# A change to a kernel

A Trainium2 kernel in Tile. Each change is traced through the code before it is run; then its result is given, and at the end why.

## The inputs

From the reference program:

~~~python
D_MODEL = 1024
BATCH = 1
SEQ = 1024
DEPTH = 2
N_MIXERS = 2
N_META = 16
Q_BLOCK = 128
META_PAD = Q_BLOCK - N_META
EPS = 1e-6
NEG_BIG = -1e30
CONV_EXPAND = 2
CONV_WIDTH = CONV_EXPAND * D_MODEL
CONV_KERNEL = 31
CONV_IN = 3 * CONV_WIDTH
DIFF_HEADS = 8
DIFF_HEAD_DIM = D_MODEL // DIFF_HEADS // 2
DIFF_V_DIM = 2 * DIFF_HEAD_DIM
DIFF_QK_WIDTH = 2 * DIFF_HEADS * DIFF_HEAD_DIM
DIFF_WIDTH = DIFF_HEADS * DIFF_V_DIM
DIFF_IN = 2 * DIFF_QK_WIDTH + 2 * DIFF_WIDTH
N_CONV_LAYERS = (DEPTH + 1) // 2
N_ATTN_LAYERS = DEPTH // 2
kernel_name = "interleaved_conformer_conv_diff_attention_trunk"
_drawn_inputs = setup_inputs
def setup_inputs(seed: int = 0) -> dict:
    key = jax.random.key(seed)
    ks = jax.random.split(key, 20)
    f32 = jnp.float32
    nrm = lambda k, shape, s: jax.random.normal(k, shape, f32) * s
    return {
        "x": nrm(ks[0], (BATCH, SEQ, D_MODEL), 1.0),
        "meta_tokens": nrm(ks[1], (N_META, D_MODEL), 1.0),
        "norm_gain": 1.0 + nrm(ks[2], (DEPTH, D_MODEL), 0.02),
        "final_norm_gain": 1.0 + nrm(ks[3], (D_MODEL,), 0.02),
        "conv_w_in": nrm(ks[4], (N_CONV_LAYERS, D_MODEL, CONV_IN), D_MODEL ** -0.5),
        "conv_dw_kernel": nrm(ks[5], (N_CONV_LAYERS, CONV_KERNEL, CONV_WIDTH), CONV_KERNEL ** -0.5),
        "conv_dw_bias": nrm(ks[6], (N_CONV_LAYERS, CONV_WIDTH), 0.01),
        "conv_ln_gain": 1.0 + nrm(ks[7], (N_CONV_LAYERS, CONV_WIDTH), 0.02),
        "conv_ln_bias": nrm(ks[8], (N_CONV_LAYERS, CONV_WIDTH), 0.01),
        "conv_w_out": nrm(ks[9], (N_CONV_LAYERS, CONV_WIDTH, D_MODEL), CONV_WIDTH ** -0.5),
        "attn_w_in": nrm(ks[10], (N_ATTN_LAYERS, D_MODEL, DIFF_IN), D_MODEL ** -0.5),
        "attn_lambda_q1": nrm(ks[11], (N_ATTN_LAYERS, DIFF_HEAD_DIM), 0.1),
        "attn_lambda_k1": nrm(ks[12], (N_ATTN_LAYERS, DIFF_HEAD_DIM), 0.1),
        "attn_lambda_q2": nrm(ks[13], (N_ATTN_LAYERS, DIFF_HEAD_DIM), 0.1),
        "attn_lambda_k2": nrm(ks[14], (N_ATTN_LAYERS, DIFF_HEAD_DIM), 0.1),
        "attn_subln_gain": 1.0 + nrm(ks[15], (N_ATTN_LAYERS, DIFF_V_DIM), 0.02),
        "attn_w_out": nrm(ks[16], (N_ATTN_LAYERS, DIFF_WIDTH, D_MODEL), DIFF_WIDTH ** -0.5),
    }
def setup_inputs(seed=0):
    import zlib
    import numpy as np
    out = dict(_drawn_inputs(seed))
    spreads = {}
    factors = {'norm_gain': 3.007,
     'final_norm_gain': 3.0,
     'conv_dw_bias': 7.074,
     'conv_ln_gain': 5.862,
     'conv_ln_bias': 8.0,
     'attn_lambda_k1': 2.695,
     'attn_lambda_q2': 2.694,
     'attn_lambda_k2': 4.03,
     'attn_subln_gain': 8.0}
    for name, (base, spread) in spreads.items():
        noise = np.random.default_rng([zlib.crc32(name.encode()), seed]).standard_normal(out[name].shape)
        drawn = base * np.exp(spread * noise) if base else spread * noise
        out[name] = __import__('jax').numpy.asarray(drawn.astype(out[name].dtype))
    for name, factor in factors.items():
        out[name] = (out[name] * factor).astype(out[name].dtype)
    return out
~~~

## The kernel

This version passes the check below. Parts that the changes do not touch are left out, as marked.

~~~python
import math
from contextlib import ExitStack
from itertools import zip_longest
import numpy as np
import concourse.bass as bass
import concourse.tile as tile
from concourse import mybir
from concourse._compat import with_exitstack
from concourse.masks import make_identity
F32 = mybir.dt.float32
F32R = mybir.dt.float32r
AF = mybir.ActivationFunctionType
ALU = mybir.AluOpType
PSUM = bass.MemoryType.PSUM
DRAM = bass.MemoryType.DRAM
P = 128
D = 1024
SEQ = 1024
META = 16
T = SEQ + META
KD = D // P
CW = 2048
CT = CW // P
TAPS = 31
HEADS = 8
HD = 64
EPS = 1e-6
LAMBDA_INIT = 0.8 - 0.6 * math.exp(-0.3 * 1)
BIG = 1e30
CH = [(0, 348), (348, 346), (694, 346)]
BANK = [(0, 512), (512, 512), (1024, 16)]
EV = (TAPS + 1) // 2
HT = T // 2
PAD = (TAPS - 1) // 2
POOL_C = 4
ZPAT = "0101010101010000"
AHEAD = 1
TLS = True
VR = 2
NSC = 3
WENG = "GGG"
KL = "G"
YL = "V"
WP = 800
HP = 500
ZP = 0
PSC = ()
LOOK = 5
YM = (5, 7, 11, 13, 15, 19, 23)
SE = "V"
NPART = 7
WARM = 8
WARM_P = 0
SQE = "AVAVAVAV_AAAAAAAA_AAAAAAAA"
SUE = "VPVPVPVP_GGGGGGGG_VGVGVGVG"
LOV = [(0, 2, 4, 6)] * 3
SR = "G"
SOE = "V"
SOH = 4
AGATE = [(7, 0)] * 3 + [(7, 1)] * 4
AQ = "GGGGGGG"
DIR0 = (False, False, False)
DIR1 = True
LOU = "VGVVVGVV_VVVVVVVG_VVVVVVVG"
GE = ("GV", "VG")
WL = "GG"
SP_R = 200
ORDER = "u0_t0_p0_u1_t1_p1_u2_t2_p2_s0_s1_s2"
FC = [(512, 256), (768, 256)]
HXM = 6
WB = 2
NP = 100
FWENG = "GV"
TAHEAD = 1
NORM0 = 1
NORM_D = 0
OUT0 = [(), (), (0,), (1, 5), (2,), (3, 6), (4,), (7,)]
POOL_0 = 3
LASTW = "GGVVVVVV"
POOL_F = 3
CWE = "VVVV"
FADD = "GVGVGVGV"
CP = 0
ZDQ = 1
STW = (3 * CT + 2,)
LNZ = 13
LN1 = 3
GREL = (6, 7)
LG = (1, 4, 7, 10, 13)
LAG = 3
RE = "GGGGGGGG"
RP = [(3, 0), (2, 0), (3, 1), (2, 1), (3, 2), (2, 2), (3, 3), (2, 3)]
OK = [(range(8), ())] * 2 + [(range(4), range(4, 8), (), ())] * 5
PRODUCTS = [
    (("+10", "+11"), ("+00",), ("+10", "-11")),
    (("+00", "+01"), ("+11",), ("-00", "+01")),
    (("+00",), ("+01", "-11"), ("+01", "+11")),
    (("+11",), ("+10", "-00"), ("+00", "+10")),
    (("+00", "+11"), ("+00", "+11"), ("+00", "+11")),
    (("+10", "-00"), ("+00", "+01"), ("+11",)),
    (("+01", "-11"), ("+10", "+11"), ("+00",)),
]
@with_exitstack
def trunk(
    ctx: ExitStack,
    tc: tile.TileContext,
    xt: bass.AP,
    xn: bass.AP,
    conv_in: bass.AP,
    conv_out: bass.AP,
    attn_in: bass.AP,
    attn_out: bass.AP,
# ... lines 113 to 118 left out
):
    nc = tc.nc
    V, A, G, PE, SP = nc.vector, nc.scalar, nc.gpsimd, nc.tensor, nc.sync
    gp = ctx.enter_context(tc.tile_pool(name="gp", bufs=1))
    dr = ctx.enter_context(tc.tile_pool(name="dr", bufs=1, space=DRAM))
    psg = ctx.enter_context(tc.tile_pool(name="pj", bufs=1, space=PSUM))
    def hn(name, shape=(P, 2, T), dt=F32R, last=False):
        return gp.tile(list(shape), dt, tag="hx" if last else "hn", name=name, bufs=1 if last else 7)
    def stage(n, name, dt=F32):
        return gp.tile([P, T], dt, tag=f"st{n % 2}", name=name, bufs=1)
    def proj(name):
        return psg.tile([P, 512], F32, tag="proj", name=name, bufs=2)
    def trans(name):
        return psg.tile([P, 512], F32, tag="trans", name=name, bufs=2)
    turn = [0]
    def mm(name):
        turn[0] += 1
        return (proj if turn[0] % 2 else trans)(name)
    scratch = []
    def small(name, w, bufs=4):
        return scratch[-1].tile([P, w], F32, tag="sm", name=name, bufs=bufs)
    ones = gp.tile([P, P], F32, name="ones")
    V.memset(ones, 1.0)
    ident = gp.tile([P, P], F32, name="ident")
    make_identity(nc, ident)
    zero = gp.tile([P, 1], F32, name="zero")
    V.memset(zero, 0.0)
    eps = gp.tile([P, 1], F32, name="eps")
    V.memset(eps, EPS)
    mod = gp.tile([P, KD, 3], F32, name="mod")
    sub_g = gp.tile([P, 1], F32, name="sub_g")
    def lo_part(eng, out_, full, hi):
        return eng.tensor_tensor(out=out_, in0=full, in1=hi, op=ALU.subtract)
    class Weights:
        def __init__(self, order, ahead, staged):
            self.staged, self.kept = staged, {}
            self.order, self.ahead, self.done, self.ready = order, ahead, 0, []
        def prepare(self):
            if self.done == len(self.order):
                return
            n = self.done
            src, eng, *rest = self.order[n]
            self.done += 1
            wf = gp.tile([P, KD, P], F32, tag="wf", name=f"wf{n}", bufs=2)
            SP.dma_start(out=wf, in_=src)
            if rest:
                for q in range(2):
                    ks = slice(4 * q, 4 * q + 4)
                    t = small(f"wo{n}_{q}", w=512).rearrange("p (k c) -> p k c", c=P)
                    SP.dma_start(out=t, in_=rest[0][:, ks])
                    WADD.tensor_tensor(out=wf[:, ks], in0=wf[:, ks], in1=t, op=rest[1])
            if n < 2:
                for q in range(2):
                    ks = slice(4 * q, 4 * q + 4)
                    (V if GE[n][q] == "V" else G).tensor_tensor(
                        out=wf[:, ks], in0=wf[:, ks], in1=mod[:, ks, 0:1].to_broadcast([P, 4, P]), op=ALU.mult
                    )
            keep = self.kept.get(n - len(self.order))
            if keep:
                wh, wl = keep()
            elif n in self.staged:
                wh, wl = stage(0, f"wh{n}", F32R), scratch[-1].tile([P, T], F32R, tag="vr", name=f"wl{n}", bufs=VR)
                wh, wl = [t[:, :D].rearrange("p (k c) -> p k c", c=P) for t in (wh, wl)]
            else:
                wh = gp.tile([P, KD, P], F32R, tag="wh", name=f"wh{n}", bufs=WB)
                wl = gp.tile([P, KD, P], F32R, tag="wl", name=f"wl{n}", bufs=WB)
            A.activation(out=wh, in_=wf, func=AF.Copy)
            lo_part(eng, wl, wf, wh.bitcast(F32))
            self.ready.append((wh, wl))
        def fill(self):
            while len(self.ready) <= self.ahead and self.done < len(self.order):
                self.prepare()
        def get(self):
            self.fill()
            return self.ready.pop(0)
    def passes(o, wh, wl, mh, ml, start=True, stop=True):
        n = len(wh)
        tot = 3 * n
        i = 0
        for a, b in ((wh, mh), (wh, ml), (wl, mh)):
            for k in range(n):
                PE.matmul(o, a[k], b[k], start=start and i == 0, stop=stop and i == tot - 1)
                i += 1
    def rstd_from(sumps, r, scale, c0, w, tmp=None, direct=False):
        x, t = tmp or (small("rs_x", w=w), small("rs_t", w=w))
        r = r[:, c0 : c0 + w]
        if not direct:
            V.tensor_scalar(out=x, in0=sumps, scalar1=scale, scalar2=EPS, op0=ALU.mult, op1=ALU.add)
            return row_rstd(x, r, t)
        A.activation(out=t, in_=sumps, func=AF.Ln, scale=scale, bias=eps)
        e = A.activation(out=r, in_=t, func=AF.Exp, scale=-0.5).ins
        V.tensor_scalar(out=x, in0=sumps, scalar1=scale, scalar2=EPS, op0=ALU.mult, op1=ALU.add)
        newton(x, r)
        return e
    def row_rstd(x, r, t=None):
        e = first_rstd(x, r, t)
        newton(x, r)
        return e
    def first_rstd(x, r, t=None):
        t = r if t is None else t
        A.activation(out=t, in_=x, func=AF.Ln)
        return A.activation(out=r, in_=t, func=AF.Exp, scale=-0.5).ins
    def newton(x, r):
        V.tensor_tensor(out=x, in0=x, in1=r, op=ALU.mult)
        V.scalar_tensor_tensor(out=x, in0=x, scalar=-0.5, in1=r, op0=ALU.mult, op1=ALU.mult)
        V.scalar_tensor_tensor(out=r, in0=x, scalar=1.5, in1=r, op0=ALU.add, op1=ALU.mult)
    def project(w, hh, hl, bank, chunks, release=False):
        wh, wl = w
        if release:
            os = [bank(ci) for ci in range(len(chunks))]
            for k in range(KD):
                for o, (c0, n) in zip(os, chunks):
# ... lines 231 to 234 left out
                    )
            for o, (c0, n) in zip(os, chunks):
                yield c0, n, o[:, :n]
            return
        for ci, (c0, n) in enumerate(chunks):
            o = bank(ci)
            passes(
                o[:, :n],
                [wh[:, k] for k in range(KD)],
                [wl[:, k] for k in range(KD)],
                [hh[k][:, c0 : c0 + n] for k in range(KD)],
                [hl[k][:, c0 : c0 + n] for k in range(KD)],
            )
            yield c0, n, o[:, :n]
    SMALL = {"V": V, "G": G}
    h1_d = dr.tile([KD, P, T], F32, name="h1_d")
    hsum = gp.tile([P, T], F32, name="hsum")
    z_after, z = [], 0
    for c in str(ZPAT).strip('z'):
        z_after.append(list(range(z, z + int(c, 16))))
        z += int(c, 16)
    z_after[-1] += range(z, CT)
    conv_weights = []
    FW = [V if c == "V" else G for c in FWENG]
    W3 = [V if c == "V" else G for c in WENG]
    for i in range(CT):
        conv_weights += [(conv_in[CT + i], V if i or WL[0] == "V" else G), (conv_in[i], V if i or WL[1] == "V" else G)]
        conv_weights += [(conv_in[2 * CT + z], V) for z in z_after[i]]
    WADD = G
    def quarter(pair, row, col):
        return conv_out[2 * pair + row, :, KD * col : KD * (col + 1)]
    for terms, _, _ in PRODUCTS:
        for pair in range(KD // 2):
            a, *b = [quarter(pair, int(t[-2]), int(t[-1])) for t in terms]
            eng = V if CWE[pair] == "V" else G
            conv_weights.append((a, eng, b[0], ALU.add if terms[1][0] == "+" else ALU.subtract) if b else (a, eng))
    conv_weights += [(attn_in[24], V), (attn_in[0], G), (attn_in[8], G)]
    for h in range(1, HEADS):
        conv_weights += [(attn_in[h], W3[0]), (attn_in[8 + h], W3[1]), (attn_in[24 + h], W3[2])]
    conv_weights += [(attn_out[m], FW[0]) for m in range(NPART)]
    conv_weights.append((attn_out[:, :, HEADS - 1, :].rearrange("m p c -> p m c"), FW[0]))
    conv_weights += [(attn_out[m], FW[0]) for m in range(NPART, KD)]
    conv_weights += [(attn_out[m], V if LASTW[m] == "V" else G) for m in range(KD)]
    weights = Weights(conv_weights, AHEAD, STW)
    with ExitStack() as st0:
        sb = st0.enter_context(tc.tile_pool(name="sb0", bufs=1))
        ps = st0.enter_context(tc.tile_pool(name="ps0", bufs=1, space=PSUM))
        scratch.append(sb)
        def big(name, dt=F32):
            return sb.tile([P, T], dt, tag="big", name=name, bufs=16)
        def buf(tag, name, dt=F32, bufs=2):
            return sb.tile([P, T], dt, tag=tag, name=name, bufs=bufs)
        def pair(name):
            return ps.tile([P, 1024], F32, tag="eo", name=name, bufs=2)
        def chunk_sums(name, terms):
            two = [pair(f"{name}_{j}") for j in range(2)]
            acc = [two[ci // 2][:, 512 * (ci % 2) : 512 * (ci % 2) + w] for ci, (_, w) in enumerate(CH)]
            for n, (t, last) in enumerate(terms):
                for ci, (c0, w) in enumerate(CH):
                    with tc.high_priority(offset=WP):
                        PE.matmul(acc[ci], ones, t[:, c0 : c0 + w], start=n == 0, stop=last)
            return acc
        chn = sb.tile([P, CT, TAPS + 3], F32, name="chn")
        x_t = [big(f"x{k}") for k in range(KD)]
        hp = [hn(f"hp{k}", last=k == KD - 1) for k in range(KD)]
        hh, hl = [t[:, 0] for t in hp], [t[:, 1] for t in hp]
        with tc.high_priority(offset=-WARM_P):
# ... lines 302 to 310 left out
        def load(ci):
            c0, w = CH[ci]
            cs = slice(c0, c0 + w)
            for k in range(KD):
                (A if ci == 0 and k % 2 else SP).dma_start(out=x_t[k][:, cs], in_=xt[k, :, cs])
# ... lines 316 to 333 left out
                        (V if e == "V" else G).tensor_tensor(out=sq, in0=sq, in1=tot[e], op=ALU.add)
# ... lines 335 to 339 left out
        def unscaled(ci):
            c0, w = CH[ci]
            cs = slice(c0, c0 + w)
            for k in range(KD):
                A.activation(out=hh[k][:, cs], in_=x_t[k][:, cs], func=AF.Copy)
                e = V if LOU.split("_")[ci][k] == "V" else G
                lo_part(e, hl[k][:, cs], x_t[k][:, cs], hh[k][:, cs].bitcast(F32))
        def scaled(ci):
            c0, w = CH[ci]
            cs = slice(c0, c0 + w)
            for k in range(KD):
                t = x_t[k][:, cs]
                V.scalar_tensor_tensor(
                    out=t, in0=t, scalar=mod[:, k, 0:1], in1=n0_r[:, cs], op0=ALU.mult, op1=ALU.mult
                )
                A.activation(out=hh[k][:, cs], in_=t, func=AF.Copy)
                lo_part(V if k in LOV[ci] else G, hl[k][:, cs], t, hh[k][:, cs].bitcast(F32))
        def first_strips(ci):
            for n, (kind, w_) in enumerate((("g", gw), ("u", uw))):
                o = last_pair[:, 512 * n : 512 * n + 512] if ci == 2 else mm(f"{kind}0_{ci}")
                (gates0, ups0)[n].extend(project(w_, hh, hl, lambda _: o, CH[ci : ci + 1]))
        gates0, ups0 = [], []
        SP.dma_start(out=mod, in_=model)
# ... lines 363 to 373 left out
        SP.dma_start(out=chn, in_=chan)
        SP.dma_start(out=sub_g, in_=subln)
        sz_d = dr.tile([2, CT, P, HT], F32, name="sz_d")
        QT = HT // 2
        def part(t, n):
            return t.rearrange("p (two s) -> p two s", two=2)[:, :, n * QT : n * QT + QT]
        ZQ = A if ZDQ else SP
        z_silu = []
        def z_gate(i):
            s = stage(i, f"sz{i}")
            with tc.high_priority(offset=WP):
                w_ = weights.get()
            zs = project(w_, hh, hl, lambda ci: mm(f"z{i}_{ci}"), CH, i == CT - 1)
            for c0, w, o in zs:
                A.activation(out=s[:, c0 : c0 + w], in_=o, func=AF.Copy)
            z_silu.append(A.activation(out=s, in_=s, func=AF.Silu).ins)
            for n in range(2):
                ZQ.dma_start(out=sz_d[n, i].rearrange("p (two s) -> p two s", two=2), in_=part(s, n))
        wc = sb.tile([P, CT, EV], F32, name="wc")
        V.tensor_copy(out=wc[:, :, 0:1], in_=chn[:, :, 0:1])
        V.tensor_tensor(out=wc[:, :, 1:EV], in0=chn[:, :, 2:TAPS:2], in1=chn[:, :, 1 : TAPS - 1 : 2], op=ALU.add)
        def odd_even(c0, w):
            for par in range(2):
                lo, hi = max(c0, par * HT), min(c0 + w, (par + 1) * HT)
                if hi > lo:
                    yield par, lo - par * HT, hi - par * HT, lo - c0, hi - c0
        v_t = []
        for i in range(CT):
            vr = sb.tile([P, 2, PAD + HT], F32, tag="vr", name=f"vr{i}", bufs=VR)
            with tc.high_priority(offset=HP):
                V.memset(vr[:, :, :PAD], 0.0)
                if i:
                    gw, uw = weights.get(), weights.get()
            gates = project(gw, hh, hl, lambda ci: mm(f"g{i}_{ci}"), CH) if i else gates0
            ups = project(uw, hh, hl, lambda ci: mm(f"u{i}_{ci}"), CH) if i else ups0
            with tc.high_priority(offset=HP):
                for ci, ((c0, w, o), (_, _, u)) in enumerate(zip(gates, ups)):
                    s = small(f"sig{i}", w=w)
                    if i == 0 and f"u{ci}" not in ORDER:
                        with tc.issue_after(last_exp):
                            A.activation(out=s, in_=o, func=AF.Sigmoid)
                    elif i:
                        A.activation(out=s, in_=o, func=AF.Sigmoid)
                    else:
                        r = n0_r[:, c0 : c0 + w]
                        V.tensor_tensor(out=s, in0=o, in1=r, op=ALU.mult)
                        with tc.issue_after(last_exp):
                            A.activation(out=s, in_=s, func=AF.Sigmoid)
                        (V if SR == "V" else G).tensor_tensor(out=s, in0=s, in1=r, op=ALU.mult)
                    for par, s0, s1, o0, o1 in odd_even(c0, w):
                        V.tensor_tensor(
                            out=vr[:, par, PAD + s0 : PAD + s1], in0=u[:, o0:o1], in1=s[:, o0:o1], op=ALU.mult
                        )
            xs = sb.tile([P, PAD + HT], F32, tag="xs", name=f"xs{i}", bufs=2)
            V.tensor_tensor(out=xs, in0=vr[:, 0], in1=vr[:, 1], op=ALU.add)
            def tap(k):
                return chn[:, i, k : k + 1]
            def ctap(k):
                return wc[:, i, k : k + 1]
            bias = tap(TAPS)
            pb = sb.tile([P, 2, HT + 1], F32, tag="pa", name=f"pb{i}", bufs=2)
            odd, cp = pb[:, 0], pb[:, 1, :HT]
            jobs = [(odd, vr[:, 1, a : a + HT + 1], tap(2 * a + 1), a == 0) for a in range(EV - 1)]
            jobs += [(cp, xs[:, a : a + HT], ctap(a), a == 0) for a in range(POOL_C)]
            pr = None
            for n, (dst, src, w, first) in enumerate(jobs):
                if first:
                    A.activation(out=dst, in_=src, func=AF.Copy, scale=w)
                    continue
                if pr is None:
                    pr, half = sb.tile([P, 2, HT + 1], F32, tag="row", name=f"pr{i}_{n}", bufs=2), 0
                else:
                    half = 1
                d = pr[:, half, : dst.shape[-1]]
                A.activation(out=d, in_=src, func=AF.Copy, scale=w)
                G.tensor_tensor(out=dst, in0=d, in1=dst, op=ALU.add)
                if half:
                    pr = None
            if POOL_C:
                G.tensor_tensor(out=cp, in0=odd[:, 1:], in1=cp, op=ALU.subtract)
            ev, co = pair(f"ev{i}")[:, :HT], pair(f"od{i}")[:, :HT]
            ev_jobs = [(ev, vr[:, 0, a : a + HT], tap(2 * a), a == 0) for a in range(EV)]
            co_jobs = [(co, xs[:, a : a + HT], ctap(a), a == POOL_C) for a in range(POOL_C, EV)]
# ... lines 457 to 475 left out
        for (c0, w), o in zip(CH, chunk_sums("mean_ps", [(hsum, True)])):
# ... lines 477 to 488 left out
        HK = CT // 2
        ln_r, lx = buf("row", "ln_r"), buf("vr", "ln_x")
        with tc.issue_after(*z_silu[LNZ : LNZ + 1]):
            A.preload_act_table_set("natural_log_exp_and_others")
        with tc.high_priority(offset=WP):
            for n in range(2):
                acc = pair(f"var_ps{n}").rearrange("p (two c) -> p two c", two=2)[:, :, :QT]
                for j, t in enumerate((sq_sum[G], sq_sum[V])):
                    for par in range(2):
                        PE.matmul(acc[:, par], ones, part(t, n)[:, par], start=j == 0, stop=j == 1)
                x = part(lx, n)
                V.tensor_scalar(out=x, in0=acc, scalar1=1.0 / CW, scalar2=EPS, op0=ALU.mult, op1=ALU.add)
                first_rstd(x, part(ln_r, n))
                if n == 0:
                    newton(x, part(ln_r, n))
        done = []
        def nat(t):
            return t.rearrange("p (s two) -> p two s", two=2)
        def y_part(k, n, last):
            i = k
            if k % 2 == 0:
                szr.append(sb.tile([P, 2, 2, QT], F32, tag="pa", name=f"szr{k}_{n}", bufs=2))
                with tc.issue_after(*loads[-1:]) if loads else ExitStack():
                    load = SP.dma_start(
                        out=szr[-1].rearrange("p i two s -> p i (two s)"),
                        in_=sz_d[n, i : i + 2].rearrange("i p c -> p i c"),
                    )
                loads.append(load.ins)
            s = szr[-1][:, k % 2]
            t = part(v_t[i], n)
            with tc.issue_after(*done[-LOOK:][:1]) if len(done) >= LOOK else ExitStack():
                V.tensor_tensor(out=t, in0=t, in1=part(ln_r, n), op=ALU.mult)
            silu = A.activation(
                out=t, in_=t, func=AF.Silu, scale=chn[:, i, TAPS + 1 : TAPS + 2],
                bias=chn[:, i, TAPS + 2 : TAPS + 3],
            ).ins
            if last:
                with tc.issue_after(silu):
                    A.preload_act_table_set("natural_log_exp_and_others")
            (V if len(y) in YM else G).tensor_tensor(out=t, in0=t, in1=s, op=ALU.mult)
            return t
        szr, loads, y = [], [], {}
        def block(name, k):
            n = int(name[2])
            kk = k + HK * int(name[1])
            if (kk, n) not in y:
                y[kk, n] = y_part(kk, n, len(y) == 2 * CT - 1)
            return y[kk, n]
        def operand(p, tiles, ks):
            terms = PRODUCTS[p][1]
            for k in ks:
                if p == 0 and k == LN1:
                    newton(part(lx, 1), part(ln_r, 1))
                if p == len(PRODUCTS) - 1:
                    t = sb.tile([P, 2, HT], F32R, tag="big", name=f"b{p}_{k}", bufs=16)
                else:
                    if k % 2 == 0:
                        twos.append(hn(f"b{p}_{k}", (P, 2, 2, HT)))
                    t = twos[-1][:, k % 2]
                tiles.append((t[:, 0], t[:, 1]))
                hi, lo = nat(t[:, 0]), nat(t[:, 1])
                full = block(terms[0], k)
                if len(terms) > 1:
                    b = block(terms[1], k)
                    total = sb.tile([P, HT], F32, tag="xs", name=f"bs{p}_{k}", bufs=2)
                    total = nat(total)
                    (G if FADD[k] == "G" else V).tensor_tensor(
                        out=total, in0=full, in1=b, op=ALU.add if terms[1][0] == "+" else ALU.subtract
                    )
                    full = total
                A.activation(out=hi, in_=full, func=AF.Copy)
                done.append(lo_part(V, lo, full, hi.bitcast(F32)).ins)
        twos, c_t = [], {}
        hx = hn("hx", dt=F32, last=True)
        c_t[1], c_t[3] = buf("row", "c1"), buf("vr", "c3", bufs=VR)
        c_t[5], c_t[7] = hx[:, 0], hx[:, 1]
        c_t[6] = hsum
        def accumulator(name, pr):
            if pr % 2 == 0:
                return [mm(f"{name}_{c}")[:, :QT] for c in range(2)]
            t = pair(name)
            return [t[:, 512 * c : 512 * c + QT] for c in range(2)]
        def add_product(p, pr, acc):
            for t in PRODUCTS[p][2]:
                m, n = 2 * pr + int(t[1]), int(t[2])
                for c, o in enumerate(acc):
                    cs = slice(n * HT + c * QT, n * HT + c * QT + QT)
                    if p < 2:
                        A.activation(out=c_t[m][:, cs], in_=o, func=AF.Copy, scale=1.0 if t[0] == "+" else -1.0)
                    else:
                        V.tensor_tensor(
                            out=c_t[m][:, cs], in0=c_t[m][:, cs], in1=o, op=ALU.add if t[0] == "+" else ALU.subtract
                        )
        def multiply(o, w, b, k):
            for c in range(2):
                cs = slice(c * QT, c * QT + QT)
                passes(
                    o[c], [w[0][:, k]], [w[1][:, k]], [b[k][0][:, cs]], [b[k][1][:, cs]],
                    start=k == 0, stop=k == HK - 1,
                )
        h2 = {}
        def next_operand(m, halves):
            if m not in h2:
                h2[m] = hn(f"g{m}", last=m == HXM)
            g1 = mod[:, m, 1:2]
            for n in halves:
                cs = slice(n * HT, n * HT + HT)
                hi, lo = h2[m][:, 0, cs], h2[m][:, 1, cs]
                A.activation(out=hi, in_=c_t[m][:, cs], func=AF.Copy, scale=g1)
                V.scalar_tensor_tensor(
                    out=lo, in0=c_t[m][:, cs], scalar=g1, in1=hi.bitcast(F32), op0=ALU.mult, op1=ALU.subtract
                )
        def finish(m):
            SP.dma_start(out=h1_d[m], in_=c_t[m])
            sq = stage(1, "hsq") if m == KD - 2 else big(f"hsq{m}")
            A.activation(out=sq, in_=c_t[m], func=AF.Square)
            if m == 4:
                total.append(stage(0, "total"))
            if not total:
                total.append(sq)
            else:
                (V if m == KD - 2 else G).tensor_tensor(
                    out=total[-1], in0=sq, in1=total[0 if m == 4 else -1], op=ALU.add
                )
        total = []
        def residual(m):
            r = buf("pa", f"xr{m}")
            SP.dma_start(out=r, in_=xn[m])
            (V if RE[m] == "V" else G).tensor_tensor(out=c_t[m], in0=c_t[m], in1=r, op=ALU.add)
        b = []
        operand(0, b, range(HK))
        for p in range(len(PRODUCTS)):
            pairs = range(KD // 2)
            nxt = []
            if p == 1:
                c_t[0], c_t[2], c_t[4] = buf("vr", "c0", bufs=VR), stage(0, "c2"), stage(1, "c4")
            if p < 2:
                with tc.high_priority(offset=CP):
                    ws = [weights.get(), weights.get()]
                os = [accumulator(f"c{p}_{pr}", pr) for pr in range(2)]
                for k in range(HK + LAG):
                    for pr, kk in ((0, k), (1, k - LAG)):
                        if 0 <= kk < HK:
                            multiply(os[pr], ws[pr], b, kk)
                for pr in range(2):
                    add_product(p, pr, os[pr])
                pairs = range(2, KD // 2)
            for n, pr in enumerate(pairs):
                with tc.high_priority(offset=CP):
                    w = weights.get()
                o = accumulator(f"c{p}_{pr}", pr)
                for k in range(HK):
                    multiply(o, w, b, k)
                add_product(p, pr, o)
                for m in range(KD):
                    if RP[m] == (p, pr):
                        residual(m)
                if p + 1 < len(PRODUCTS):
                    operand(p + 1, nxt, OK[p][n])
                if p == len(PRODUCTS) - 2:
                    next_operand(2 * pr + 1, range(2))
                    finish(2 * pr + 1)
                if p == len(PRODUCTS) - 1:
                    next_operand(2 * pr, range(2))
                    finish(2 * pr)
            b = nxt
        hh, hl = [h2[k][:, 0] for k in range(KD)], [h2[k][:, 1] for k in range(KD)]
        total = total[-1]
    with ExitStack() as st1:
        sb = st1.enter_context(tc.tile_pool(name="sb1", bufs=1))
        ps = st1.enter_context(tc.tile_pool(name="ps1", bufs=1, space=PSUM))
        scratch.append(sb)
        def qk(name, shape=(P, T), dt=F32R):
            return sb.tile(list(shape), dt, tag="qk", name=name, bufs=10)
        def pt(name, shape=(P, T), dt=F32):
            return sb.tile(list(shape), dt, tag="p", name=name, bufs=4)
        def ev(name):
            return sb.tile([P, 512], F32, tag="ev", name=name, bufs=2)
        def bank(tag, name, bufs):
            return ps.tile([P, 512], F32, tag=tag, name=name, bufs=bufs)
        def score(name):
            return bank("score", name, NSC)
        rst = hsum
        nx = pt("nx")
        with tc.high_priority(offset=NP):
            for ci, (c0, w) in enumerate(CH):
                acc = trans(f"n1_{ci}")[:, :w]
                PE.matmul(acc, ones, total[:, c0 : c0 + w], start=True, stop=True)
                rstd_from(acc, rst, 1.0 / D, c0, w, (nx[:, c0 : c0 + w], rst[:, c0 : c0 + w]), DIR1)
        rt = gp.tile([P, 9], F32, name="rt")
        rt_ps = trans("rt_ps")
# ... lines 680 to 691 left out
        SP.dma_start(out=base, in_=dist)
        lv = small("lv", w=4 * HD)
        SP.dma_start(out=lv[0:1], in_=lam_vec)
        lp = small("lp", w=2 * HD)
        ls = gp.tile([1, 4], F32, name="ls")
# ... lines 697 to 703 left out
        A.activation(out=ls[:, 0:2], in_=ls[:, 0:2], func=AF.Exp)
        V.tensor_tensor(out=ls[:, 2:3], in0=ls[:, 1:2], in1=ls[:, 0:1], op=ALU.subtract)
        V.tensor_scalar(out=ls[:, 3:4], in0=ls[:, 2:3], scalar1=-LAMBDA_INIT, scalar2=None, op0=ALU.add)
        nl_ps = trans("nl_ps")
        PE.matmul(nl_ps[:, 0:1], ones[0:1, :], ls[:, 3:4], start=True, stop=True)
        neg_lam = gp.tile([P, 1], F32, name="neg_lam")
        V.tensor_copy(out=neg_lam, in_=nl_ps[:, 0:1])
        sub_s = gp.tile([P, 1], F32, name="sub_s")
        V.tensor_scalar(out=sub_s, in0=sub_g, scalar1=1.0 - LAMBDA_INIT, scalar2=None, op0=ALU.mult)
        v_d = dr.tile([HEADS, P, 2, 8, P], F32, name="v_d")
        vm_d = dr.tile([HEADS, 80, 4, P], F32, name="vm_d")
# ... lines 715 to 719 left out
        def at(name, shape):
            return sb.tile(list(shape), F32R, tag="at", name=name, bufs=6)
        def value_weights(half):
            if half == 0:
                w = [qk(f"wv0_{n}", (P, 2, 512)) for n in range(KD)]
            else:
                w = [at(f"wv1_{n}", (P, 2, 512)) for n in range(KD - 2)]
                two = sb.tile([P, 2, 2, 512], F32R, tag="v", name="wv1_v", bufs=1)
                w += [two[:, 0], two[:, 1]]
            wvh, wvl = w[: KD // 2], w[KD // 2 :]
            for j in range(4):
                wf = gp.tile([P, KD, P], F32, tag="wf", name=f"wf{half}_{j}", bufs=2)
# ... lines 732 to 738 left out
        def values(half, wvh, wvl):
            hs = slice(4 * half, 4 * half + 4)
            def heads(t):
                return t.rearrange("p (h e) -> p h e", h=4)
            for b in range(9):
# ... lines 744 to 756 left out
                else:
                    hm = sb.tile([P, KD, 2, r], F32R, tag="y2", name=f"hm{half}", bufs=2)
# ... lines 759 to 792 left out
        za_d = dr.tile([HEADS, P, SEQ], F32, name="za_d")
        ya_d = dr.tile([HEADS, P, 2, SEQ], F32, name="ya_d")
        RQ = [(META, 512), (META + 512, 512)]
# ... lines 796 to 837 left out
        ones_r = sb.tile([P, P], F32R, name="ones_r")
        A.activation(out=ones_r, in_=ones, func=AF.Copy)
        cor = sb.tile([80, 256], F32R, name="cor")
        A.activation(out=cor, in_=zero[:80].to_broadcast([80, 256]), func=AF.Copy)
        y_last, pool_ops = [], {}
        def attention(h, q2, k2, kl, sz):
            slope = 2.0 ** -(8.0 * (h + 1) / HEADS)
            vt = sb.tile([P, 2, 8, P], F32R, tag="v", name=f"v{h}", bufs=1)
            vm = sb.tile([80, 4, P], F32R, tag="vm", name=f"vm{h}", bufs=1)
# ... lines 847 to 849 left out
            for j in range(4):
# ... lines 851 to 854 left out
                for half in range(2):
# ... lines 856 to 860 left out
                    for m in range(2):
                        ms = slice(64 * m, 64 * m + 64)
                        p = pt(f"p{h}_{i}_{m}")
                        st = gp.tile([P, 8], F32, tag="stat", name=f"st{h}_{i}_{m}", bufs=6)
# ... lines 865 to 941 left out
                if h < SOH:
                    sr = sb.tile([P, 2, 256], F32R, tag="y2", name=f"sr{h}_{j}", bufs=2)
# ... lines 944 to 957 left out
                if h == HEADS - 1 and j < 2:
                    if j == 0:
                        y_last.append([sb.tile([P, 512], F32R, tag="ev", name=f"y0{u}", bufs=2) for u in range(2)])
                    yh, yl = [t[:, js] for t in y_last[0]]
                else:
                    y2 = sb.tile([P, 2, 256], F32R, tag="y2", name=f"yb{h}_{j}", bufs=2)
# ... lines 964 to 974 left out
        for half in range(2):
# ... lines 976 to 982 left out
        def strip_pair(make):
            return lambda: [make(u)[:, :D].rearrange("p (k c) -> p k c", c=P) for u in range(2)]
        def kept_v():
            two = sb.tile([P, 2, D], F32R, tag="v", name="wo_v", bufs=1)
            return [two[:, u].rearrange("p (k c) -> p k c", c=P) for u in range(2)]
# ... lines 988 to 992 left out
        last = HEADS - 1
# ... lines 994 to 1000 left out
        f_t.append(stage(0, "f7")[:, :SEQ])
        def heads_out(m, c0, w, wh, wl, k0, k1, split):
            cs = slice(c0, c0 + w)
            o = proj(f"ao{m}_{c0}_{k0}")[:, :w]
# ... lines 1005 to 1017 left out
            return V.tensor_tensor(out=f_t[m][:, cs], in0=o, in1=f_t[m][:, cs], op=ALU.add).ins
        def squares(m, c0, w, tot, apart=False):
            cs = slice(c0, c0 + w)
            sq = pt(f"fsq{m}_{c0}", (P, w))
            A.activation(out=sq, in_=f_t[m][:, cs], func=AF.Square)
            if tot is not None and not apart:
                G.tensor_tensor(out=sq, in0=sq, in1=tot, op=ALU.add)
            return sq
        def norm_scale(c0, w, terms, pre=()):
            cs = slice(c0, c0 + w)
            acc = bank("oo", f"ft{c0}", 1)[:, :w]
            for n, sq in enumerate(terms):
                PE.matmul(acc, ones, sq, start=n == 0, stop=n == len(terms) - 1)
            x, t, r = (pt(f"f{v}{c0}", (P, w)) for v in "xtr")
            for m in pre:
                A.activation(out=f_t[m][:, cs], in_=f_t[m][:, cs], func=AF.Copy, scale=mod[:, m, 2:3])
            rstd_from(acc, r, 1.0 / D, 0, w, (x, t), True)
            return r
        def norm_out(m, c0, w, r, pre=(), to=None):
            f = f_t[m][:, c0 : c0 + w]
            o = f if to is None else to
            if m in pre:
                G.tensor_tensor(out=o, in0=f, in1=r, op=ALU.mult)
            else:
                V.scalar_tensor_tensor(out=o, in0=f, scalar=mod[:, m, 2:3], in1=r, op0=ALU.mult, op1=ALU.mult)
            if to is None:
                SP.dma_start(out=out[m, :, c0 : c0 + w], in_=f)
# ... lines 1045 to 1061 left out
        weights.ahead = TAHEAD
        strips, tot0, pairs = [], tot, [f2[:, :, 768:]]
        pre0 = range(KD - POOL_0, KD)
        for c0, w in FC:
# ... lines 1066 to 1083 left out
            if c0 + w == SEQ:
                outs[:2] = f_t[0][:, c0:], f_t[1][:, c0:]
                for m in range(2, KD, 2):
                    t = ev(f"fo{m}")[:, : 2 * w] if m < 6 else sb.tile([P, 2 * w], F32, tag="y2", name="fo6", bufs=2)
# ... lines 1088 to 1095 left out
def _strips(w):
    kd, n = w.shape
    return np.ascontiguousarray(w.reshape(kd // P, P, n // P, P).transpose(2, 1, 0, 3))
def _arrays(i):
# ... lines 1100 to 1106 left out
    return {
        "xt": np.concatenate([h[0::2], h[1::2]], axis=0).T.reshape(KD, P, T),
        "xn": h.T.reshape(KD, P, T),
        "conv_in": _strips(i["conv_w_in"][0]),
        "conv_out": _strips(i["conv_w_out"][0]),
        "attn_in": _strips(i["attn_w_in"][0]),
        "attn_out": _strips(i["attn_w_out"][0]),
        "chan": chan.reshape(TAPS + 3, CT, P).transpose(2, 1, 0),
        "model": model.reshape(3, KD, P).transpose(2, 1, 0),
        "lam_vec": np.stack(
# ... lines 1117 to 1121 left out
def _program(arrays):
    import concourse.bacc as bacc
    nc = bacc.Bacc("TRN2", target_bir_lowering=False, num_devices=1)
    args = [
        nc.dram_tensor(n, a.shape, mybir.dt.from_np(a.dtype), kind="ExternalInput").ap() for n, a in arrays.items()
    ]
    args.append(nc.dram_tensor("out", (KD, P, SEQ), F32, kind="ExternalOutput").ap())
    with tile.TileContext(nc, schedule_with_timeline_sim=TLS) as tc:
        trunk(tc, *args)
    return nc
def kernel(**inputs):
    from concourse.bass_utils import run_bass_kernel_spmd
    arrays = {n: np.ascontiguousarray(a) for n, a in _arrays({n: np.asarray(a) for n, a in inputs.items()}).items()}
    nc = _program(arrays)
    r = run_bass_kernel_spmd(nc, [arrays], core_ids=[0])
    return np.ascontiguousarray(r.results[0]["out"].reshape(D, SEQ).T)[None]
~~~

## The check

Each version is built for the chip and then run in the instruction-level simulator with its race detector on. The run must end, and the outputs must be finite and agree with the reference within bounds. A version can fail by a data race, a semaphore race, a deadlock, NaN or inf, wrong values, a read of memory that it has not written, or a refusal by the build. The simulator fills memory that was never written with NaN and refuses most reads of bytes that still belong to an earlier tile. Tile gives a tile its slot at its first write; tiles of one tag take their slots in the order in which the code first writes them, while other ready work may be reordered; a deadlock over slots is found when the kernel is built.

## Change 1, to the kernel above

~~~diff
--- before.py
+++ after.py
@@ -78,8 +78,7 @@
 POOL_0 = 3
 LASTW = "GGVVVVVV"
 POOL_F = 3
-CWE = "VVVV"
-FADD = "GVGVGVGV"
+CWE = "VV"
 CP = 0
 ZDQ = 1
 STW = (3 * CT + 2,)
@@ -88,18 +87,8 @@
 GREL = (6, 7)
 LG = (1, 4, 7, 10, 13)
 LAG = 3
-RE = "GGGGGGGG"
-RP = [(3, 0), (2, 0), (3, 1), (2, 1), (3, 2), (2, 2), (3, 3), (2, 3)]
-OK = [(range(8), ())] * 2 + [(range(4), range(4, 8), (), ())] * 5
-PRODUCTS = [
-    (("+10", "+11"), ("+00",), ("+10", "-11")),
-    (("+00", "+01"), ("+11",), ("-00", "+01")),
-    (("+00",), ("+01", "-11"), ("+01", "+11")),
-    (("+11",), ("+10", "-00"), ("+00", "+10")),
-    (("+00", "+11"), ("+00", "+11"), ("+00", "+11")),
-    (("+10", "-00"), ("+00", "+01"), ("+11",)),
-    (("+01", "-11"), ("+10", "+11"), ("+00",)),
-]
+SQA = "GGGGGGGV"
+OK = [(), (), range(0, 3), range(3, 6), range(6, 9), range(9, 12), range(12, 16), ()]
 @with_exitstack
 def trunk(
     ctx: ExitStack,
@@ -157,16 +146,10 @@
             if self.done == len(self.order):
                 return
             n = self.done
-            src, eng, *rest = self.order[n]
+            src, eng = self.order[n]
             self.done += 1
             wf = gp.tile([P, KD, P], F32, tag="wf", name=f"wf{n}", bufs=2)
             SP.dma_start(out=wf, in_=src)
-            if rest:
-                for q in range(2):
-                    ks = slice(4 * q, 4 * q + 4)
-                    t = small(f"wo{n}_{q}", w=512).rearrange("p (k c) -> p k c", c=P)
-                    SP.dma_start(out=t, in_=rest[0][:, ks])
-                    WADD.tensor_tensor(out=wf[:, ks], in0=wf[:, ks], in1=t, op=rest[1])
             if n < 2:
                 for q in range(2):
                     ks = slice(4 * q, 4 * q + 4)
@@ -260,14 +243,11 @@
     for i in range(CT):
         conv_weights += [(conv_in[CT + i], V if i or WL[0] == "V" else G), (conv_in[i], V if i or WL[1] == "V" else G)]
         conv_weights += [(conv_in[2 * CT + z], V) for z in z_after[i]]
-    WADD = G
-    def quarter(pair, row, col):
-        return conv_out[2 * pair + row, :, KD * col : KD * (col + 1)]
-    for terms, _, _ in PRODUCTS:
-        for pair in range(KD // 2):
-            a, *b = [quarter(pair, int(t[-2]), int(t[-1])) for t in terms]
-            eng = V if CWE[pair] == "V" else G
-            conv_weights.append((a, eng, b[0], ALU.add if terms[1][0] == "+" else ALU.subtract) if b else (a, eng))
+    def out_strip(m, half):
+        return conv_out[m, :, KD * half : KD * (half + 1)], V if CWE[half] == "V" else G
+    conv_weights += [out_strip(m, half) for half in range(2) for m in range(2)]
+    conv_weights += [out_strip(m, half) for m in range(2, KD) for half in range(2)]
+    conv_weights += [out_strip(m, half) for m in range(KD) for half in range(2)]
     conv_weights += [(attn_in[24], V), (attn_in[0], G), (attn_in[8], G)]
     for h in range(1, HEADS):
         conv_weights += [(attn_in[h], W3[0]), (attn_in[8 + h], W3[1]), (attn_in[24 + h], W3[2])]
@@ -424,7 +404,7 @@
                         V.tensor_tensor(
                             out=vr[:, par, PAD + s0 : PAD + s1], in0=u[:, o0:o1], in1=s[:, o0:o1], op=ALU.mult
                         )
-            xs = sb.tile([P, PAD + HT], F32, tag="xs", name=f"xs{i}", bufs=2)
+            xs = sb.tile([P, PAD + HT], F32, tag="xs", name=f"xs{i}", bufs=3)
             V.tensor_tensor(out=xs, in0=vr[:, 0], in1=vr[:, 1], op=ALU.add)
             def tap(k):
                 return chn[:, i, k : k + 1]
@@ -516,8 +496,11 @@
                 loads.append(load.ins)
             s = szr[-1][:, k % 2]
             t = part(v_t[i], n)
+            src = t
+            if n:
+                t = sb.tile([P, 2, QT], F32, tag="xs", name=f"y{k}_{n}", bufs=3)
             with tc.issue_after(*done[-LOOK:][:1]) if len(done) >= LOOK else ExitStack():
-                V.tensor_tensor(out=t, in0=t, in1=part(ln_r, n), op=ALU.mult)
+                V.tensor_tensor(out=t, in0=src, in1=part(ln_r, n), op=ALU.mult)
             silu = A.activation(
                 out=t, in_=t, func=AF.Silu, scale=chn[:, i, TAPS + 1 : TAPS + 2],
                 bias=chn[:, i, TAPS + 2 : TAPS + 3],
@@ -525,67 +508,52 @@
             if last:
                 with tc.issue_after(silu):
                     A.preload_act_table_set("natural_log_exp_and_others")
-            (V if len(y) in YM else G).tensor_tensor(out=t, in0=t, in1=s, op=ALU.mult)
+            (V if n * CT + k in YM else G).tensor_tensor(out=t, in0=t, in1=s, op=ALU.mult)
             return t
-        szr, loads, y = [], [], {}
-        def block(name, k):
-            n = int(name[2])
-            kk = k + HK * int(name[1])
-            if (kk, n) not in y:
-                y[kk, n] = y_part(kk, n, len(y) == 2 * CT - 1)
-            return y[kk, n]
-        def operand(p, tiles, ks):
-            terms = PRODUCTS[p][1]
+        szr, loads = [], []
+        def operand(n, ks):
             for k in ks:
-                if p == 0 and k == LN1:
+                if n == 0 and k == LN1:
                     newton(part(lx, 1), part(ln_r, 1))
-                if p == len(PRODUCTS) - 1:
-                    t = sb.tile([P, 2, HT], F32R, tag="big", name=f"b{p}_{k}", bufs=16)
+                full = y_part(k, n, n == 1 and k == CT - 1)
+                if n:
+                    t = sb.tile([P, 2, HT], F32R, tag="big", name=f"b{n}_{k}", bufs=16)
                 else:
                     if k % 2 == 0:
-                        twos.append(hn(f"b{p}_{k}", (P, 2, 2, HT)))
+                        twos.append(hn(f"b{n}_{k}", (P, 2, 2, HT), last=k == CT - 2))
                     t = twos[-1][:, k % 2]
-                tiles.append((t[:, 0], t[:, 1]))
+                b[n].append((t[:, 0], t[:, 1]))
                 hi, lo = nat(t[:, 0]), nat(t[:, 1])
-                full = block(terms[0], k)
-                if len(terms) > 1:
-                    b = block(terms[1], k)
-                    total = sb.tile([P, HT], F32, tag="xs", name=f"bs{p}_{k}", bufs=2)
-                    total = nat(total)
-                    (G if FADD[k] == "G" else V).tensor_tensor(
-                        out=total, in0=full, in1=b, op=ALU.add if terms[1][0] == "+" else ALU.subtract
-                    )
-                    full = total
                 A.activation(out=hi, in_=full, func=AF.Copy)
                 done.append(lo_part(V, lo, full, hi.bitcast(F32)).ins)
-        twos, c_t = [], {}
-        hx = hn("hx", dt=F32, last=True)
-        c_t[1], c_t[3] = buf("row", "c1"), buf("vr", "c3", bufs=VR)
-        c_t[5], c_t[7] = hx[:, 0], hx[:, 1]
-        c_t[6] = hsum
-        def accumulator(name, pr):
-            if pr % 2 == 0:
+        twos, b = [], [[], []]
+        homes = [
+            lambda name: buf("row", name), lambda name: hsum, lambda name: stage(1, name),
+            lambda name: buf("vr", name, bufs=VR), lambda name: sb.tile([P, T], F32, name=name),
+            lambda name: buf("vr", name, bufs=VR), lambda name: sb.tile([P, T], F32, name=name), lambda name: buf("pa", name),
+        ]
+        c_t = {}
+        def accumulator(name, m):
+            if m % 2 == 0:
                 return [mm(f"{name}_{c}")[:, :QT] for c in range(2)]
             t = pair(name)
             return [t[:, 512 * c : 512 * c + QT] for c in range(2)]
-        def add_product(p, pr, acc):
-            for t in PRODUCTS[p][2]:
-                m, n = 2 * pr + int(t[1]), int(t[2])
-                for c, o in enumerate(acc):
-                    cs = slice(n * HT + c * QT, n * HT + c * QT + QT)
-                    if p < 2:
-                        A.activation(out=c_t[m][:, cs], in_=o, func=AF.Copy, scale=1.0 if t[0] == "+" else -1.0)
-                    else:
-                        V.tensor_tensor(
-                            out=c_t[m][:, cs], in0=c_t[m][:, cs], in1=o, op=ALU.add if t[0] == "+" else ALU.subtract
-                        )
-        def multiply(o, w, b, k):
+        def multiply(o, w, n, k):
+            wh, wl = w[k // HK]
             for c in range(2):
                 cs = slice(c * QT, c * QT + QT)
                 passes(
-                    o[c], [w[0][:, k]], [w[1][:, k]], [b[k][0][:, cs]], [b[k][1][:, cs]],
-                    start=k == 0, stop=k == HK - 1,
+                    o[c], [wh[:, k % HK]], [wl[:, k % HK]], [b[n][k][0][:, cs]], [b[n][k][1][:, cs]],
+                    start=k == 0, stop=k == CT - 1,
                 )
+        def add_residual(m, n, o):
+            r = sb.tile([P, HT], F32, tag="xs", name=f"xr{m}_{n}", bufs=3)
+            SP.dma_start(out=r, in_=xn[m, :, n * HT : n * HT + HT])
+            if m not in c_t:
+                c_t[m] = homes[m](f"c{m}")
+            for c in range(2):
+                cs = slice(n * HT + c * QT, n * HT + c * QT + QT)
+                V.tensor_tensor(out=c_t[m][:, cs], in0=o[c], in1=r[:, c * QT : c * QT + QT], op=ALU.add)
         h2 = {}
         def next_operand(m, halves):
             if m not in h2:
@@ -598,62 +566,49 @@
                 V.scalar_tensor_tensor(
                     out=lo, in0=c_t[m][:, cs], scalar=g1, in1=hi.bitcast(F32), op0=ALU.mult, op1=ALU.subtract
                 )
-        def finish(m):
-            SP.dma_start(out=h1_d[m], in_=c_t[m])
-            sq = stage(1, "hsq") if m == KD - 2 else big(f"hsq{m}")
-            A.activation(out=sq, in_=c_t[m], func=AF.Square)
-            if m == 4:
-                total.append(stage(0, "total"))
-            if not total:
-                total.append(sq)
-            else:
-                (V if m == KD - 2 else G).tensor_tensor(
-                    out=total[-1], in0=sq, in1=total[0 if m == 4 else -1], op=ALU.add
-                )
-        total = []
-        def residual(m):
-            r = buf("pa", f"xr{m}")
-            SP.dma_start(out=r, in_=xn[m])
-            (V if RE[m] == "V" else G).tensor_tensor(out=c_t[m], in0=c_t[m], in1=r, op=ALU.add)
-        b = []
-        operand(0, b, range(HK))
-        for p in range(len(PRODUCTS)):
-            pairs = range(KD // 2)
-            nxt = []
-            if p == 1:
-                c_t[0], c_t[2], c_t[4] = buf("vr", "c0", bufs=VR), stage(0, "c2"), stage(1, "c4")
-            if p < 2:
-                with tc.high_priority(offset=CP):
-                    ws = [weights.get(), weights.get()]
-                os = [accumulator(f"c{p}_{pr}", pr) for pr in range(2)]
-                for k in range(HK + LAG):
-                    for pr, kk in ((0, k), (1, k - LAG)):
-                        if 0 <= kk < HK:
-                            multiply(os[pr], ws[pr], b, kk)
-                for pr in range(2):
-                    add_product(p, pr, os[pr])
-                pairs = range(2, KD // 2)
-            for n, pr in enumerate(pairs):
-                with tc.high_priority(offset=CP):
-                    w = weights.get()
-                o = accumulator(f"c{p}_{pr}", pr)
-                for k in range(HK):
-                    multiply(o, w, b, k)
-                add_product(p, pr, o)
-                for m in range(KD):
-                    if RP[m] == (p, pr):
-                        residual(m)
-                if p + 1 < len(PRODUCTS):
-                    operand(p + 1, nxt, OK[p][n])
-                if p == len(PRODUCTS) - 2:
-                    next_operand(2 * pr + 1, range(2))
-                    finish(2 * pr + 1)
-                if p == len(PRODUCTS) - 1:
-                    next_operand(2 * pr, range(2))
-                    finish(2 * pr)
-            b = nxt
+        def squares_sum(m, n):
+            ns = slice(n * HT, n * HT + HT)
+            if m == 0:
+                A.activation(out=total[:, ns], in_=c_t[m][:, ns], func=AF.Square)
+                return
+            sq = sb.tile([P, HT], F32, tag="xs", name=f"hsq{m}_{n}", bufs=3)
+            A.activation(out=sq, in_=c_t[m][:, ns], func=AF.Square)
+            (V if SQA[m] == "V" else G).tensor_tensor(out=total[:, ns], in0=sq, in1=total[:, ns], op=ALU.add)
+        def strip_weights(m):
+            with tc.high_priority(offset=CP):
+                return [weights.get(), weights.get()]
+        operand(0, range(CT))
+        with tc.high_priority(offset=CP):
+            ws = [[weights.get()], [weights.get()]]
+        os = [accumulator(f"c0_{m}", m) for m in range(2)]
+        for k in range(CT + LAG):
+            for m, kk in ((0, k), (1, k - LAG)):
+                if 0 <= kk < CT:
+                    if kk == HK:
+                        with tc.high_priority(offset=CP):
+                            ws[m].append(weights.get())
+                    multiply(os[m], ws[m], 0, kk)
+        for m in range(2):
+            add_residual(m, 0, os[m])
+        total = stage(0, "total")
+        for m in range(2):
+            squares_sum(m, 0)
+        for n in range(2):
+            for m in range(0 if n else 2, KD):
+                w = strip_weights(m)
+                if n:
+                    next_operand(m, [0])
+                o = accumulator(f"c{n}_{m}", m)
+                for k in range(CT):
+                    multiply(o, w, n, k)
+                add_residual(m, n, o)
+                squares_sum(m, n)
+                if n == 0:
+                    operand(1, OK[m])
+                else:
+                    next_operand(m, [1])
+                    SP.dma_start(out=h1_d[m], in_=c_t[m])
         hh, hl = [h2[k][:, 0] for k in range(KD)], [h2[k][:, 1] for k in range(KD)]
-        total = total[-1]
     with ExitStack() as st1:
         sb = st1.enter_context(tc.tile_pool(name="sb1", bufs=1))
         ps = st1.enter_context(tc.tile_pool(name="ps1", bufs=1, space=PSUM))
@@ -1121,7 +1076,7 @@
     }
 def _program(arrays):
     import concourse.bacc as bacc
-    nc = bacc.Bacc("TRN2", target_bir_lowering=False, num_devices=1)
+    nc = bacc.Bacc("TRN2", target_bir_lowering=False, num_devices=1, dynamic_dma_scratch_size=8192)
     args = [
         nc.dram_tensor(n, a.shape, mybir.dt.from_np(a.dtype), kind="ExternalInput").ap() for n, a in arrays.items()
     ]
~~~

### Trace

1. The hunks, in order.
- Constants: `CWE` shrinks to "VV". `FADD`, `RE`, `RP` and `PRODUCTS` go, `SQA` arrives, and `OK` becomes eight entries.
- `prepare`: the two-source weight add goes, and with it the `wo` tiles of tag "sm".
- Weight order: 28 product strips become 32 `out_strip` entries.
- `xs`: bufs 2 to 3.
- `y_part`: for n=1 the result goes to a new "xs" tile.
- `operand`: one block per (n,k), in "hn"/"hx" for n=0 and "big" for n=1.
- `homes`: `c_t` lives in row, hsum, st1, vr, own tile, vr, own tile, pa.
- `multiply`, `add_residual`, `squares_sum` and the main loops are rewritten.
- `_program`: `dynamic_dma_scratch_size=8192`.

2. Removed names. `RE`, `RP`, `FADD`, `WADD`, `quarter` and `add_product` have no printed use left. `src, eng = self.order[n]` needs pairs, and every conv and attention entry appended is a pair. `CWE[half]` indexes 0 and 1 only. Closed.

3. Do gets match the order? Indices 0..47 are conv_in. Then come 48=(m0,h0), 49=(m1,h0), 50=(m0,h1), 51=(m1,h1), 52=(m2,h0), 53=(m2,h1), and so on. That is 4+12+16=32 entries. The gets are two before the loop, one for m=0 at k=8, one for m=1 at k=11, 6·2 for n=0 and 8·2 for n=1, which is 32. At k=8 `ws[0].append` receives 50, the second half of m0. At k=11 `ws[1]` receives 51. `wh, wl = w[k // HK]` with `k % HK` picks rows 0..7 of the right half. `_strips(conv_w_out)` has shape [8,128,16,128], so `conv_out[m, :, 8*half:8*half+8]` is [128,8,128], the shape of `wf`. The attention entries therefore start where their consumers expect. Closed.

4. Do the weight slots cycle? `AHEAD=1`. The get of 49 prepares 50, the staged one (`STW`=50), in st0 and "vr". Index 51 takes the wh slot of 48, whose readers are m0 with kk 0..7. Index 52 takes the slot of 49, last read at k=10. Getting 53 prepares 54, whose slot is that of 52, read by matmuls written later in the code. Those matmuls need only 52, 53, the operands and an accumulator, and never 54, so the write of 54 just waits. Closed.

5. Tag "vr", two slots: vr15, the Vector-side `lsq` tiles, `ln_x`, `wl50`, `c3`, `c5`. `ln_x` is last used by `newton(part(lx, 1), ...)` at k=3 of operand 0. `wl50` is last read by m0, kk=15. `c3` is first written at m=3 and `c5` at m=5, both afterwards, and no later "vr" request appears. Tag st0: `wh50`, then `total`, first written in `squares_sum(0, 0)` after m0's matmuls. st1 holds `c2` alone. "row": `ln_r` keeps one slot until k=15 of n=1, and `c0` takes the other. "pa": the `szr` pairs alternate, and `c7` is first written at m=7 after the last `szr` (k=14, created in m=6). Closed.

6. Tag "hn", seven slots. Operand 0 creates tiles at k=0,2,...,12, which is seven, and k=14 goes to "hx" by `last=k == CT - 2`. This matches hp0..6 plus hp7, which are dead once the z projections end. `g0` is first written in n=1, after every matmul reading `b[0]` in the code. g0..g5 and g7 are seven, and g6 takes hx. Closed.

7. Tag "big", sixteen slots. Could `b1_0` wait for itself if the v tiles fill the tag? `v_t[0]` is read in half 0 by operand 0, and in half 1 only by `in0=src`, with the result sent to an "xs" tile. That read precedes `b1_0`'s first write and does not depend on it, so v_0 frees first. Middle trip k=7: v_7 frees in the same way. Last, k=15. Writing y in place would have kept v_k alive until `lo_part`; the new tile avoids that. Closed.

8. Tag "xs", three slots: xs15, xr0_0, xr1_0, hsq1_0, xr2_0, hsq2_0, y0_1, y1_1, y2_1, xr3_0. Each tile is consumed by work depending only on earlier requests: y0_1 is consumed by `hi` and `lo_part` into `b1_0`, and xr by the V add. The edge from `done[-LOOK:]` names a Vector instruction five blocks back, whose slots come earlier. Every printed request says bufs=3. No cycle.

9. `OK` for m=2..6 covers 0-3, 3-6, 6-9, 9-12 and 12-16, all sixteen blocks. k=3 starts a new call but reads `szr[-1]` of k=2, column 1, which is right. `b[1]` is complete before n=1. `newton` on half 1 of `ln_r` ran at k=3 of operand 0, ahead of y0_1.

10. Values. y is [P,2,QT], parity by position, and `nat` writes it interleaved, so columns are tokens n*520..n*520+519. `xn[m, :, n*HT:...]` has the same natural order. Accumulator c covers 260 columns, 1040 bytes, within one bank. `start` holds only at k=0's first matmul and `stop` only at k=15's last. Interleaved m0 and m1 use different banks: mm tiles against a `pair`. proj 2, trans 2 and two 2-bank pairs make 8. No group clears another's written bits, which the Trainium skill's PSUM page says would give wrong sums silently. The plain product plus residual is what the seven products assembled. Closed.

11. Engines. `add_residual` is Vector with one PSUM input and one SBUF input, inside the PSUM page's limit. GpSimd's adds in `squares_sum` and multiplies in `y_part` are all SBUF. ScalarE copies and squares SBUF.

12. `total`: for each half, m=0 writes Square first and m=1..7 add; both halves are complete before `total[:, c0:c0+w]` is read. `rst = hsum` overwrites `c1` only after its tracked `h1_d[1]` store and `next_operand` reads. All eight `h1_d` stores are issued in n=1 after both halves. Each `c_t` half is written before `next_operand` reads it: half 0 in n=0, half 1 just before `next_operand(m, [1])`.

13. Space, in bytes, rounding to 32. gp: hn 58240, hx 8320, st0+st1 8320, wf+wh+wl 24576, hsum 4160, ones+ident 1024, small ones about 512. Sum about 105152. sb0: big 66560, chn 2176, vr 8560, wc 1024, xs 3·2144=6432, pa 8336, row 8336, c4+c6 8320, and "sm", now at most 348 wide, 4·1392=5568. Sum 115312. Together 220464. The SBUF page gives 229376 active with 16384 of scratch by default; with 8192 the limit is at most 221184, leaving at most 720. The earlier version by the same count is 220464−10464+2624=212624 under about 212992, so unseen tiles hold at most about 368. The growth is 10464 against 8192+2624=10816 freed. It fits unless an unseen stage-0 `small` is wider than 348.

14. `c4` and `c6` are untagged but named differently. If a default tag came from something shared, they would contend for one slot. Every other untagged tile is identified the same way, by `name=`, and that builder rule cannot be traced further. The halved scratch matters only to DMAs issued from GpSimd; the printed ones are on SP and ACT. Parts of attention are left out.

15. Weighing. No certain fault appears. The residual risks are the margin of at most 720 bytes and the untagged pair, both build refusals or slot stalls. The riskiest new access is `b1_k` taking v_k's "big" slot while y_k is live, closed by `t = sb.tile([P, 2, QT], F32, tag="xs", ...)` with `in0=src`. The forecast is a pass.

Verdict before the run: it passes the check (chance of passing: 86 in 100).

### Result

The version passed the check. It also gave the right result on a Trainium2 chip.

## Why change 1 passed

A near version deadlocked:

~~~text
DeadlockException: Deadlock detected!
Tile c6_7004 (needed by I-7005, InstTensorTensor from kernel.py::556) is waiting for a slot of tag 'row' of pool 'sb0' (bufs=2); all of that tag's slots are held by c0_6314, ln_r_5964.
Tile szr14_1_7143 (needed by I-7144, InstDMACopy from kernel.py::492) is waiting for a slot of tag 'pa' of pool 'sb0' (bufs=2); all of that tag's slots are held by c7_7137, szr12_1_7010.
Tile xr1_1_7393 (needed by I-7394, InstDMACopy from kernel.py::551) is waiting for a slot of tag 'xr' of pool 'sb0' (bufs=2); all of that tag's slots are held by xr0_1_7273, xr6_0_7002.
[cut]
~~~

From that version to this one (the hunks that bear on the fault; 5 others are left out):

~~~diff
--- before.py
+++ after.py
@@ -531,5 +531,5 @@
             lambda name: buf("row", name), lambda name: hsum, lambda name: stage(1, name),
             lambda name: buf("vr", name, bufs=VR), lambda name: sb.tile([P, T], F32, name=name),
-            lambda name: buf("vr", name, bufs=VR), lambda name: buf("row", name), lambda name: buf("pa", name),
+            lambda name: buf("vr", name, bufs=VR), lambda name: sb.tile([P, T], F32, name=name), lambda name: buf("pa", name),
         ]
         c_t = {}
~~~

The easiest place to break was the home of `c6`. Tag "row" has two slots. After `c0` takes one, `ln_r` keeps the other until `y_part(15, 1)` reads `part(ln_r, n)`. `add_residual(6, 0, o)` first writes `c6` before `operand(1, OK[6])`, so `c6` must not need that slot. It does not: its entry is `lambda name: sb.tile([P, T], F32, name=name)`.

The near version had `buf("row", name)` there. Its message says so: `c6_7004` waits for tag 'row', held by `c0_6314` and `ln_r_5964`. `ln_r` is released only after blocks 12 to 15. Their "xs" tiles are first written after `hsq6_0`, which reads `c6`; this link is likely, since the message does not name it. The `xr6_0_7002` entry is likely a consequence, as that tile feeds the `c6` add.

The `szr14` entry shows `c7` and `szr12` on "pa". There `c7` came ahead of `szr14`; with `range(12, 16)` it follows. That alone would not cure "row", because `c6` is written before `operand(1, OK[6])` in both versions (not run).

The rule is slot at first write, in code order within a tag, read together with the code and the message.

The trace in hindsight. The forecast was right. Step 5 decided it: "row" holds `ln_r` to k=15 and `c0`, with `c6` outside the tag. It never says that `c6` there would lock, and step 15 ranks `b1_k` as riskiest.

Step 13 is false under its own "rounding to 32": "vr 8560" is 8576, "pa 8336" and "row 8336" are 8384 each, "5568" is 5632. The sb0 sum is 115488, the total about 220640 and the margin at most about 544, not "720"; the earlier total is about 212736, leaving at most about 256, not "368"; freed is 10752, not "10816". The conclusion stands.

Step 14 rested on an unprinted tag rule and left-out attention; the result settles the doubt about the untagged pair and the fit.

To carry over. When a long-lived accumulator shares a tag with a statistic, list the tag's holders at the accumulator's first write, and, where they hold all of that tag's slots, check that some holder's last reader does not queue, through another tag, behind a reader of that accumulator.
